# A change to a kernel

A Trainium2 kernel in raw Bass. Each change is traced through the code before it is run; then its result is given, and at the end why.

## The inputs

From the reference program:

~~~python
D_MODEL = 1024
BATCH = 1
SEQ = 512
DEPTH = 1
D_MIX = D_MODEL
D_A = D_MIX // 2
D_B = D_MIX - D_A
N_HEADS_A = 8
HEAD_DIM_A = D_A // N_HEADS_A
N_GROUPS_B = 8
GROUP_DIM_B = D_B // N_GROUPS_B
CHUNK = 128
CONV_WIDTH = 31
D_IN = 2 * D_A + 2 * D_B
D_FF = -(-8 * D_MODEL // (3 * 256)) * 256
N_MOD = 6
EPS = 1e-6
DEPTH_2 = 2
HEAD_DIM = 64
FOX_HEADS = 8
NSA_HEADS = 8
NSA_KV_GROUPS = 2
NSA_GROUP_SIZE = NSA_HEADS // NSA_KV_GROUPS
CMP_BLOCK = 32
CMP_STRIDE = 16
SLC_BLOCK = 64
N_SELECT = 16
WINDOW = 512
Q_BLOCK = 128
POOL_WINDOWS = (2, 4, 8, 16)
POOL_GROUP = D_MODEL // len(POOL_WINDOWS)
FFN_HIDDEN = -(-8 * D_MODEL // (3 * 256)) * 256
RMS_EPS = 1e-6
NEG_INF = -1e30
BIG = 1e30
N_EVEN = (DEPTH_2 + 1) // 2
N_ODD = DEPTH_2 // 2
MIX_WIDTH = (FOX_HEADS + NSA_HEADS) * HEAD_DIM
KV_DIM = NSA_KV_GROUPS * HEAD_DIM
IN_COLS = sum(IN_SIZES)
_drawn_inputs = setup_inputs
def setup_inputs(seed=0):
    out = dict(first_inputs(seed))
    for name, value in second_inputs(seed + 1).items():
        if name != "x":
            out[name + "_2"] = value
    return out
def setup_inputs(seed=0):
    import zlib
    import numpy as np
    out = dict(_drawn_inputs(seed))
    spreads = {}
    factors = {'b_in': 4.644, 'a_ln_g': 4.483, 'a_ln_b': 8.0, 'b_conv_b': 4.27, 'b_gn_b': 6.684}
    for name, (base, spread) in spreads.items():
        noise = np.random.default_rng([zlib.crc32(name.encode()), seed]).standard_normal(out[name].shape)
        drawn = base * np.exp(spread * noise) if base else spread * noise
        out[name] = __import__('jax').numpy.asarray(drawn.astype(out[name].dtype))
    for name, factor in factors.items():
        out[name] = (out[name] * factor).astype(out[name].dtype)
    return out
~~~

## The kernel

This version passes the check below. Parts that the changes do not touch are left out, as marked.

~~~python
from contextlib import ExitStack
import numpy as np
import concourse.bass as bass
from concourse import mybir
F32 = mybir.dt.float32
F32R = mybir.dt.float32r
ALU = mybir.AluOpType
ACT = mybir.ActivationFunctionType
P = 128
S = 512
D = 1024
C = D // P
TC = S // P
DA = D // 2
CA = DA // P
HA = 8
GB = 8
TAPS = 31
FF = 2816
CF = FF // P
KH = CF // 2
NH = 8
DH = 64
NCMP = (S // 16) - 1
CMPB = 32
DVE_TAPS = 8
EPS = 1e-6
NEG = -1e30
_SIZES = [("c", 8), ("ada_b", 64), ("norm1", 8), ("norm2", 8), ("normf", 8), ("b_in", 16), ("gn_g", 4),
          ("gn_b", 4), ("conv_b", 4), ("conv_w", 4 * TAPS), ("on_a", 4), ("on_b", 4), ("norm_g2", 64),
          ("pool_s", 8)]
COL = {}
# ... lines 33 to 36 left out
NVEC = _at
ADA_N = 8
ADA_A = 2 * C
ADA_B = (ADA_N - 2) * C
R_P1 = ADA_A // 4
G = {"w_out": 2, "ffi0": 11, "ffo0": 4, "att5": 2, "att6": 4, "att_out": 2, "ffi1": 11, "ffo1": 4,
# ... lines 43 to 50 left out
def build_program(nc, xT, vec, ada_w, w_in, w_out, ffi, ffo, ln_rows, ws, bs, att_w, att_out, bf, pe, w1, w2,
                  pool_w, f2i, f2o, outT):
    ctx = ExitStack()
    with ctx:
        def sb(name, shape, dt=F32):
            return ctx.enter_context(nc.sbuf_tensor(name, shape, dt))
        def sem(name):
            return ctx.enter_context(nc.semaphore(name))
        RAW = [sb(f"raw{i}", [P, KH * P]) for i in range(4)]
        WH = [sb(f"w_hi{i}", [P, KH * P], F32R) for i in range(2)]
        WL = [sb(f"w_lo{i}", [P, KH * P], F32R) for i in range(2)]
        X = sb("x_res", [P, C, S])
        HH = sb("h_hi", [P, C, S], F32R)
        HL = sb("h_lo", [P, C, S], F32R)
        TMP = sb("tmp", [P, 2, S])
        TMP2 = sb("tmp2", [P, 2, S])
        VEC = sb("vec_sb", [P, NVEC])
        MOD = sb("mod", [P, 64])
        GS = sb("gs", [P, 3, C])
        PG = sb("pool_gs", [P, C])
        CACT = sb("c_act", [P, C])
        IDN = sb("ident", [P, P])
        ONE = sb("ones", [P, P])
        STAT = sb("stat", [P, 16])
        NHALF = sb("nhalf", [P, 4])
        ACC = TMP2[:, 0, :]
        DG = TMP2[:, 1, :]
        LX, LA, LE, NG = TMP[0:NH, 0, :], TMP[0:NH, 1, :], TMP2[0:NH, 0, :], TMP2[0:3 * NH, 1, :]
        PS = [ctx.enter_context(nc.psum_tensor(f"bank{i}", [P, S], F32)) for i in range(8)]
        NS, RB = PS[6], PS[7]
        with ExitStack() as life:
            def lb(name, shape, dt=F32):
                return life.enter_context(nc.sbuf_tensor(name, shape, dt))
            U = lb("u_act", [P, CA, S])
            V = lb("v_act", [P, CA, S])
            Y = lb("y_pad", [P, CA, S + TAPS - 1])
            SIG = lb("sig", [P, S])
            CV = lb("conv", [P, CA, S])
            VT = lb("v_tok", [P, TC, DA])
            LNR = lb("ln_rows_sb", [P, 2, DA])
            WS = lb("ws_sb", [P, HA, P])
            BS = lb("bs_sb", [P, CA, P])
            YA = V
            GD = lb("gd", [P, P])
            GSEL = lb("gsel", [P, 2])
            SELG = lb("selg", [GB, CA, P])
            BN = lb("bn", [P, TC, 6])
            MV = lb("mv", [P, TC, 2])
            R32 = lb("r32", [P, 3, 32])
            AAC = lb("ada_acc", [P, ADA_N, D])
            AWB = lb("ada_w", [P, 4, D])
            R8 = SIG[0:GB, :]
        with ExitStack() as life:
            def lb2(name, shape, dt=F32):
                return life.enter_context(nc.sbuf_tensor(name, shape, dt))
            with ExitStack() as sub:
                W1B = sub.enter_context(nc.sbuf_tensor("w1b", [P, 2, CMPB, P], F32))
            AH = lb2("ao_hi", [P, C, S], F32R)
            AL = lb2("ao_lo", [P, C, S], F32R)
            W2B = lb2("w2b", [P, 2, P])
            PEB = lb2("peb", [P, 2, CMPB])
            BF = lb2("bf_sb", [NH, 1])
            LF = lb2("log_f_sum", [NH, S])
            CTK = lb2("c_tok", [P, TC, NH])
            GT = lb2("g_tok", [P, TC, 3 * NH])
            with ExitStack() as sub:
                KE = sub.enter_context(nc.sbuf_tensor("ke", [P, 2, NCMP, CMPB], F32))
            FB = lb2("fox_bias", [P, 2, 10 * P])
            G1 = lb2("g1", [P, 2, NCMP])
            KCF = lb2("kcf", [P, 2, NCMP])
            VCT = lb2("vct", [NCMP, P])
            KS = lb2("k_slc", [P, S])
            KW = lb2("k_win", [P, S])
            VF = lb2("vf", [P, S])
            VST = lb2("v_slc_tok", [P, TC, P])
            VWT = lb2("v_win_tok", [P, TC, P])
            FQ = lb2("fq", [P, S])
            FK = lb2("fk", [P, S])
            NQ = lb2("nq", [P, S])
            FVT = lb2("fv_tok", [P, TC, P])
            CSEL = lb2("c_sel", [NH, 2, S])
            DM = lb2("dist", [P, S])
            DC = lb2("dist_cmp", [P, TC, NCMP])
            CM = lb2("mask_cmp", [P, TC, NCMP])
            ALB = lb2("alibi", [P, 2, S])
            CLB = lb2("alibi_cmp", [P, 2, TC, NCMP])
            SL = lb2("slopes", [P, NH])
            CTS = lb2("c_tok_it", [P, TC, 2])
            GTS = lb2("g_it", [P, TC, 2, 4])
            SC = lb2("scores", [P, 8, S])
            PT = lb2("p_t", [P, 3, S])
            AST = lb2("att_stat", [P, 3, 32])
        with ExitStack() as life:
            def lb3(name, shape, dt=F32):
                return life.enter_context(nc.sbuf_tensor(name, shape, dt))
            FH = lb3("hid_hi", [P, CF, S], F32R)
            FL = lb3("hid_lo", [P, CF, S], F32R)
            M = lb3("m_out", [P, C, S])
        with ExitStack() as life:
            PUT = life.enter_context(nc.sbuf_tensor("pool_u", [P, C, S], F32))
            PCS = life.enter_context(nc.sbuf_tensor("pool_cs", [P, 2, S + 16], F32))
            PINV = life.enter_context(nc.sbuf_tensor("pool_inv", [P, 4, S], F32))
            PIN = life.enter_context(nc.sbuf_tensor("pool_in", [P, C, S], F32))
            PTM = life.enter_context(nc.sbuf_tensor("pool_tmp", [P, 2, S], F32))
# ... lines 155 to 180 left out
            def __init__(self, count, at, n_acc_):
                self.count = count
                self.sq, self.used, self.acc, self.t, self.hi, self.lo = at
                self.acc_end = at[2] + n_acc_
# ... lines 185 to 193 left out
        def split_hi(n, par, s, kc, rnd, first=False):
            nc.scalar.wait_ge(ld[s], 16 * (rnd + 1))
            if not first:
                nc.scalar.wait_ge(mm, n - 1)
            nc.scalar.activation(WH[par][:, 0:kc * P], RAW[s][:, 0:kc * P], ACT.Copy).then_inc(whi, 1)
        def split_lo(n, par, s, kc):
            nc.vector.wait_ge(whi, n + 1)
            nc.vector.tensor_tensor(WL[par][:, 0:kc * P], RAW[s][:, 0:kc * P],
                                    WH[par][:, 0:kc * P].bitcast(F32), ALU.subtract).then_inc(wlo, 1)
        def groups(eng, count, uniform, body):
            n = count if uniform else count - 1
            if n:
                with eng.Fori(0, n) as g:
                    body(g, False)
            if not uniform:
                body(count - 1, True)
        def follow(name):
            return {"w_out": (C, ROUND["ffi0"]), "ffi0": (KH, ROUND["ffo0"]), "ffo0": (C, ROUND["att5"]),
                    "att5": (C, ROUND["att6"]), "att6": (C, ROUND["att_out"]), "att_out": (C, ROUND["ffi1"]),
                    "ffi1": (KH, ROUND["ffo1"]), "ffo1": None, "ffi2": (KH, ROUND["ffo2"]), "ffo2": None}[name]
        def kc_of(name):
            return KH if name.startswith("ffo") else C
        def phase_splits(name, eng, step, evac):
            kc, nxt = kc_of(name), follow(name)
            uniform = nxt is not None and nxt[0] == kc
            def body(g, last):
                for t in range(4):
                    n = N0[name] + 4 * g + t
                    if t < 2:
                        step(n + 2, t % 2, t + 2, kc, ROUND[name] + g)
                    elif not last:
                        step(n + 2, t % 2, t - 2, kc, ROUND[name] + g + 1)
                    elif nxt is not None:
                        step(n + 2, t % 2, t - 2, nxt[0], nxt[1])
                    evac(g, t)
            groups(eng, G[name], uniform, body)
        def act_step(n, par, s, kc, rnd):
            split_hi(n, par, s, kc, rnd)
        def dve_step(n, par, s, kc, rnd):
            split_lo(n, par, s, kc)
        def block(n, par, kc, hi, lo, k0, bank, start, stop, ready=None):
            pe_ = nc.tensor
            pe_.wait_ge(wlo, n + 1)
            for k in range(kc):
                if ready is not None:
                    pe_.wait_ge(n_lo, ready + k + 1)
                w_h, w_l = WH[par][:, k * P:(k + 1) * P], WL[par][:, k * P:(k + 1) * P]
                pe_.matmul(bank[:, :], w_h, hi[:, k0 + k, :], start=start and k == 0, stop=False)
                pe_.matmul(bank[:, :], w_h, lo[:, k0 + k, :], start=False, stop=False)
                last = pe_.matmul(bank[:, :], w_l, hi[:, k0 + k, :], start=False, stop=stop and k == kc - 1)
            last.then_inc(mm, 1)
        def pe_phase(name, hi, lo, ready):
            with nc.tensor.Fori(0, G[name]) as g:
                for t in range(4):
                    nc.tensor.wait_ge(ev[t % 2], O0[name] // 2 + 2 * g + t // 2)
                    block(N0[name] + 4 * g + t, t % 2, C, hi, lo, 0, PS[t % 2], True, True,
                          ready if t == 0 else None)
        def pe_down(name, hid_ready):
            with nc.tensor.Fori(0, G[name]) as g:
                for t in range(4):
                    if t % 2 == 0:
                        nc.tensor.wait_ge(ev[t // 2], O0[name] // 2 + g)
                    nc.tensor.wait_ge(hid_ready, KH * (t % 2 + 1))
                    block(N0[name] + 4 * g + t, t % 2, KH, FH, FL, KH * (t % 2), PS[t // 2],
                          t % 2 == 0, t % 2 == 1)
        def pe_sum(nj_):
            nc.tensor.wait_ge(n_acc, nj_.acc_end)
            for i in range(TC):
                m = nc.tensor.matmul(NS[:, i:i + 1], ACC[:, i * P:(i + 1) * P], ONE[:, 0:1], start=True, stop=True)
            m.then_inc(n_used, 1)
        def pe_bcast(nj_):
            nc.tensor.wait_ge(n_dg, nj_.count)
            nc.tensor.matmul(RB[:, :], ONE[:, :], DG, start=True, stop=True).then_inc(n_rb, 1)
        def dve_diag(nj_, width):
            nc.vector.wait_ge(n_used, nj_.used + 1)
            nc.vector.tensor_scalar(STAT[:, 0:4], NS[:, 0:4], 1.0 / width, EPS, ALU.mult, ALU.add).then_inc(n_ms, 1)
            nc.vector.wait_ge(n_rs, nj_.count)
            nc.vector.tensor_tensor(DG.rearrange("p (i t) -> p i t", i=TC),
                                    IDN[:, :].rearrange("p (i t) -> p i t", i=1).to_broadcast([P, TC, P]),
                                    STAT[:, 4:8].rearrange("p (i t) -> p i t", t=1).to_broadcast([P, TC, P]),
                                    ALU.mult).then_inc(n_dg, 1)
        def pool_rsqrt(nj_):
            nc.gpsimd.wait_ge(n_ms, nj_.count)
            nc.gpsimd.tensor_tensor(STAT[:, 4:8], STAT[:, 0:4], NHALF[:, 0:4], ALU.pow).then_inc(n_rs, 1)
        def sq_p1(k):
            return (U if k < CA else V)[:, k % CA, :]
        def sq_m(k):
            return M[:, k, :]
        def act_squares(nj_, K, src, ready, dst):
            for k in range(K):
                ready(k)
                nc.scalar.activation(dst(k), src(k), ACT.Square).then_inc(n_sq, 1)
        def pool_sum(nj_, K, sq):
            nc.gpsimd.wait_ge(n_sq, nj_.sq + 1)
            for k in range(1, K):
                nc.gpsimd.wait_ge(n_sq, nj_.sq + k + 1)
                if k > 1:
                    nc.gpsimd.wait_ge(n_acc, nj_.acc + k - 1)
                nc.gpsimd.tensor_tensor(ACC, sq(k), sq(0) if k == 1 else ACC, ALU.add).then_inc(n_acc, 1)
        def act_parts(nj_, K, k0=0, shift=None):
            for k in range(K):
                nc.scalar.wait_ge(n_t, nj_.t + k + 1)
                if shift is None:
                    nc.scalar.activation(HH[:, k0 + k, :], TMP[:, k % 2, :], ACT.Copy).then_inc(n_hi, 1)
                else:
                    nc.scalar.activation(HH[:, k0 + k, :], TMP[:, k % 2, :], ACT.Identity,
                                         bias=shift(k)).then_inc(n_hi, 1)
        def dve_parts(nj_, K, src, gain, k0=0, shift=None):
            nc.vector.wait_ge(n_rb, nj_.count)
            def low(k):
                nc.vector.wait_ge(n_hi, nj_.hi + k + 1)
                hi = HH[:, k0 + k, :].bitcast(F32)
                if shift is None:
                    nc.vector.tensor_tensor(HL[:, k0 + k, :], TMP[:, k % 2, :], hi, ALU.subtract).then_inc(n_lo, 1)
                else:
                    nc.vector.scalar_tensor_tensor(HL[:, k0 + k, :], TMP[:, k % 2, :], shift(k), hi, ALU.add,
                                                   ALU.subtract).then_inc(n_lo, 1)
# ... lines 311 to 318 left out
        def vcol(name, k):
            return VEC[:, COL[name] + k:COL[name] + k + 1]
        def dve_clear_acc(nj_):
            nc.vector.memset(ACC, 0.0).then_inc(n_acc, 1)
        def dve_gated(nj_, name, m, b, gate0):
            cnt = O0[name] // 2
            nc.vector.wait_ge(mm, m[1])
            nc.vector.scalar_tensor_tensor(X[:, bass.ds(m[0], 1), :], PS[b][:, :].rearrange("p (a s) -> p a s", a=1),
                                           MOD[:, bass.ds(gate0 + m[0], 1)], X[:, bass.ds(m[0], 1), :],
                                           ALU.mult, ALU.add).then_inc(ev[b], 1)
            nc.vector.wait_ge(n_sq, nj_.sq + m[0] + 1)
            nc.vector.wait_ge(n_acc, nj_.acc + m[0] + 1)
            nc.vector.tensor_tensor(ACC, ACC, TMP[:, b, :], ALU.add).then_inc(n_acc, 1)
        def act_gated(nj_, name, m, b, half):
            nc.scalar.wait_ge(ev[b], O0[name] // 2 + half + 1)
            nc.scalar.activation(TMP[:, b:b + 1, :], X[:, bass.ds(m, 1), :], ACT.Square).then_inc(n_sq, 1)
        def act_m(nj_, name, m, b, done, gain, sqscale=None):
            nc.scalar.wait_ge(mm, done)
            nc.scalar.activation(M[:, bass.ds(m, 1), :], PS[b][:, :].rearrange("p (a s) -> p a s", a=1), ACT.Copy,
                                 scale=gain)
            nc.scalar.wait_ge(n_acc, nj_.acc + m)
            if sqscale is None:
                nc.scalar.activation(TMP[:, b, :], PS[b][:, :], ACT.Square).then_inc(ev[b], 1)
            else:
                nc.scalar.activation(TMP[:, b, :], PS[b][:, :], ACT.Square, scale=sqscale).then_inc(ev[b], 1)
        def dve_m(nj_, name, m, b, half):
            nc.vector.wait_ge(ev[b], O0[name] // 2 + half + 1)
            nc.vector.wait_ge(n_acc, nj_.acc + m + 1)
            nc.vector.tensor_tensor(ACC, ACC, TMP[:, b, :], ALU.add).then_inc(n_acc, 1)
        def dve_add_normed(nj_, xs):
            nc.vector.wait_ge(n_rb, nj_.count)
            def add(k):
                nc.vector.wait_ge(n_t, nj_.t + k + 1)
                nc.vector.tensor_tensor(X[:, k, :], X[:, k, :], TMP[:, k % 2, :], ALU.add).then_inc(xs, 1)
            for k in range(C):
                if k >= 2:
                    nc.vector.wait_ge(xs, k - 1)
                nc.vector.tensor_tensor(TMP[:, k % 2, :], M[:, k, :], RB[:, :], ALU.mult).then_inc(n_t, 1)
                if k >= 1:
                    add(k - 1)
            add(C - 1)
        ff = [{k: sem(f"ffn{j}_{k}") for k in ("hid_hi", "hid_lo")} for j in range(3)]
        xs = [sem(f"x_renewed{j}") for j in range(5)]
        def act_ffi(name, s, g, t):
            j, o = 2 * g + t // 2, O0[name] // 2 + 2 * g + t // 2
            if t % 2 == 0:
                nc.scalar.wait_ge(mm, N0[name] + 4 * g + t + 1)
                nc.scalar.activation(TMP[:, t // 2, :], PS[0][:, :], ACT.Silu).then_inc(ev[0], 1)
            else:
                nc.scalar.wait_ge(ev[1], o + 1)
                nc.scalar.activation(FH[:, bass.ds(j, 1), :], TMP2[:, t // 2:t // 2 + 1, :],
                                     ACT.Copy).then_inc(s["hid_hi"], 1)
        def dve_ffi(name, s, g, t):
            j, o = 2 * g + t // 2, O0[name] // 2 + 2 * g + t // 2
            if t % 2 == 1:
                nc.vector.wait_ge(mm, N0[name] + 4 * g + t + 1)
                nc.vector.wait_ge(ev[0], o + 1)
                nc.vector.wait_ge(wlo, N0[name] + 4 * g + t + 2)
                nc.vector.tensor_tensor(TMP2[:, t // 2, :], TMP[:, t // 2, :], PS[1][:, :],
                                        ALU.mult).then_inc(ev[1], 1)
                nc.vector.wait_ge(s["hid_hi"], j + 1)
                nc.vector.tensor_tensor(FL[:, bass.ds(j, 1), :], TMP2[:, t // 2:t // 2 + 1, :],
                                        FH[:, bass.ds(j, 1), :].bitcast(F32), ALU.subtract).then_inc(s["hid_lo"], 1)
        j1 = {k: sem("p1_" + k) for k in (
            "vt", "vtc", "bn", "bna", "msv", "rsv", "ln1", "ln", "conv", "gm", "xc", "sq", "var", "v32", "sd", "rc",
# ... lines 384 to 387 left out
        a6 = {k: sem("a6_" + k) for k in (
            "csel", "cb", "fb", "fbm", "stg", "fvt", "fvc", "qk", "sc", "ex", "cm", "mx", "rc", "rg", "nm",
            "tr", "pt", "pv", "of", "oh", "ol")}
        p10 = {k: sem("p10_" + k) for k in ("u", "z", "cs", "d", "e", "in", "inv")}
        KIND = ("fox", "cmp", "slc", "win")
        def item(x):
            g, j = divmod(x, 4)
            i, half = divmod(g, 2)
            return KIND[j], i, half, (NCMP if j == 1 else (i + 1) * P)
        def foff(i):
            return (0, P, 3 * P, 6 * P)[i]
# ... lines 399 to 402 left out
            def load(s, src, width):
                sp.dma_start(RAW[s][:, 0:width], src).then_inc(ld[s], 16)
            def ada_block(i):
                return ada_w[bass.ds(i, 1), :, :].rearrange("a p n -> (a p) n")
# ... lines 407 to 413 left out
            def load_ada(i, src):
                sp.dma_start(AWB[:, i % 4, :], src).then_inc(ld_ada[i % 4], 16)
# ... lines 416 to 437 left out
            def stream(name, src, width, base=0, first=0):
                with sp.Fori(first, G[name]) as g:
                    for s in range(4):
                        sp.wait_ge(wlo, N0[name] + 4 * g + s - 3)
                        load(s, src[bass.ds(base + 4 * g + s, 1), :, :].rearrange("a p n -> (a p) n"), width)
# ... lines 443 to 463 left out
        def _(pool):
            cnt = [0]
            def chain(ins):
                cnt[0] += 1
                ins.then_inc(pool_chain, 1)
                pool.wait_ge(pool_chain, cnt[0])
# ... lines 470 to 490 left out
            with pool.Fori(0, ADA_N - 2) as j:
                acc = AAC[:, bass.ds(2 + j, 1), :].rearrange("p a n -> p (a n)")
                for k in range(C):
# ... lines 494 to 496 left out
                    pool.sem_inc(wait_held, 1)
                    pool.tensor_tensor(acc, AWB[:, k % 4, :], acc, ALU.add).then_inc(ada_used, 1)
            pool.wait_ge(ld_ws, 16)
            pool.affine_select(out=WS[:, :, :], in_=WS[:, :, :], compare_op=ALU.is_ge, fill=0.0, base=0,
# ... lines 501 to 557 left out
        def _(pe_):
            def ada_sums(j, bank, sem_, count):
                pe_.wait_ge(sem_, count)
                for k in range(C):
                    m = pe_.matmul(bank[:, C * j + k:C * j + k + 1], AAC[:, j, k * P:(k + 1) * P], ONE[:, 0:1],
                                   start=True, stop=True)
                m.then_inc(ada_sum, 1)
# ... lines 565 to 584 left out
            for c in range(CA):
                pe_.wait_ge(j1["conv"], TAPS * (c + 1))
                if c >= 2:
                    pe_.wait_ge(j1["xc"], c - 1)
                pe_.matmul(PS[4 + c % 2][:, :], GD[:, :], CV[:, c, :], start=True, stop=True).then_inc(j1["gm"], 1)
            for c in range(CA):
                pe_.wait_ge(j1["sq"], c + 1)
# ... lines 592 to 613 left out
            for c in range(CA):
                if c >= 2:
                    pe_.wait_ge(j1["gx"], c - 1)
                pe_.matmul(PS[4 + c % 2][:, :], SELG[:, c, :], R8[:, :], start=True, stop=True).then_inc(j1["gb"], 1)
            pe_sum(nj["na"])
            pe_bcast(nj["na"])
# ... lines 620 to 636 left out
            pe_bcast(nj["q0"])
            def lin(name, g, t, ready=None):
                pe_.wait_ge(ev[t % 2], O0[name] // 2 + 2 * g + t // 2)
                block(N0[name] + 4 * g + t, t % 2, C, HH, HL, 0, PS[t % 2], True, True, ready)
# ... lines 641 to 661 left out
            for kv in range(2):
                pe_.wait_ge(a5["g1"], kv + 1)
                pe_.matmul(PS[2 + kv][:, 64:64 + NCMP], W2B[:, kv, :], G1[:, kv, :], start=True,
                           stop=True).then_inc(a5["kc2"], 1)
            def v_turn(dst, bank, wait_for, cnt, done, src):
                pe_.wait_ge(wait_for, cnt)
                for i in range(TC):
                    m = pe_.transpose(bank[:, i * P:(i + 1) * P], src[:, i * P:(i + 1) * P], IDN[:, :])
                m.then_inc(done, 1)
            pe_.wait_ge(a5["ctc"], 2)
            v_turn(VST, PS[4], ev[1], O0["att5"] // 2 + 3, a5["vt"], VF)
            lin("att5", 1, 2)
            lin("att5", 1, 3)
            pe_.wait_ge(a5["kcf"], 2)
            pe_.transpose(PS[2][0:NCMP, P:2 * P], KCF[:, 1, :], IDN[:, :]).then_inc(a5["vct"], 1)
            v_turn(VWT, PS[5], ev[1], O0["att5"] // 2 + 4, a5["vt"], VF)
            with pe_.Fori(0, 4) as it:
                for t in range(4):
                    lin("att6", it, t)
                for half in range(2):
                    pe_.wait_ge(a6["csel"], 2 * it + half + 1)
                    pe_.matmul(PS[2 + half][:, :], ONE[0:NH, :], CSEL[:, half, :], start=True,
                               stop=True).then_inc(a6["cb"], 1)
                pe_.wait_ge(ev[0], O0["att6"] // 2 + 2 * it + 2)
                for i in range(TC):
                    m = pe_.transpose(PS[4][:, i * P:(i + 1) * P], VF[:, i * P:(i + 1) * P], IDN[:, :])
                m.then_inc(a6["fvt"], 1)
                pe_.wait_ge(ev[1], O0["att6"] // 2 + 2 * it + 2)
                pe_.wait_ge(a6["fbm"], 8 * it + 8)
                def qk(x):
                    kind, i, half, L = item(x)
                    if x >= 2:
                        pe_.wait_ge(a6["sc"], 32 * it + x - 1)
                    q = slice(64 * half, 64 * half + 64)
                    lhs = (FQ if kind == "fox" else NQ)[q, i * P:(i + 1) * P]
                    rhs = {"fox": FK[q, 0:L], "cmp": KCF[q, 0, :], "slc": KS[q, 0:L], "win": KW[q, 0:L]}[kind]
                    pe_.matmul(PS[2 + x % 2][:, 0:L], lhs, rhs, start=True, stop=True).then_inc(a6["qk"], 1)
                def turn(x):
                    kind, i, half, L = item(x)
                    pe_.wait_ge(a6["nm"], 32 * it + x + 1)
                    if x >= 2:
                        pe_.wait_ge(a6["pt"], 32 * it + x - 1)
                    elif x == 0:
                        pe_.wait_ge(a6["fvc"], it + 1)
                    bank = PS[4 + x % 2]
                    if kind == "cmp":
                        m = pe_.transpose(bank[0:NCMP, 0:P], SC[:, x % 8, 0:NCMP], IDN[:, :])
                    else:
                        for j in range(i + 1):
                            m = pe_.transpose(bank[:, j * P:(j + 1) * P], SC[:, x % 8, j * P:(j + 1) * P], IDN[:, :])
                    m.then_inc(a6["tr"], 1)
                def pv(x):
                    kind, i, half, L = item(x)
                    pe_.wait_ge(a6["pt"], 32 * it + x + 1)
                    q = slice(64 * half, 64 * half + 64)
                    bank = PS[6] if kind == "fox" else PS[7]
                    dst = bank[q, i * P:(i + 1) * P]
                    if kind == "cmp":
                        m = pe_.matmul(dst, VCT[:, q], PT[0:NCMP, x % 3, 0:P], start=True, stop=False,
                                       skip_group_check=True)
                    else:
                        vt = {"fox": FVT, "slc": VST, "win": VWT}[kind]
                        for j in range(i + 1):
                            m = pe_.matmul(dst, vt[:, j, q], PT[:, x % 3, j * P:(j + 1) * P],
                                           start=(kind == "fox" and j == 0),
                                           stop=(kind != "slc" and j == i), skip_group_check=True)
                    m.then_inc(a6["pv"], 1)
                for g in range(9):
                    a, b = 4 * g, 4 * g - 4
                    if g < 8:
                        qk(a)
                        qk(a + 1)
                    if g > 0:
                        turn(b)
                    if g < 8:
                        qk(a + 2)
                    if g > 0:
                        turn(b + 1)
                        pv(b)
                    if g < 8:
                        qk(a + 3)
                    if g > 0:
                        turn(b + 2)
                        pv(b + 1)
                        turn(b + 3)
                        pv(b + 2)
                        pv(b + 3)
            with pe_.Fori(0, G["att_out"]) as g:
                for t in range(4):
                    if t == 0:
                        pe_.wait_ge(a6["ol"], 8)
# ... lines 753 to 785 left out
        def _(act):
# ... lines 787 to 793 left out
            for n in range(16):
# ... lines 795 to 800 left out
                if n < 8:
                    if n % 2:
                        if c >= 1:
                            act.wait_ge(ev[0], c + 1)
                        act.activation(SIG[:, :], PS[1][:, :], ACT.Sigmoid, bias=vcol("b_in", n)).then_inc(ev[1], 1)
                elif n < 12:
                    act.activation(V[:, n - 8, :], PS[b][:, :], ACT.Gelu, bias=vcol("b_in", n)).then_inc(ev[b], 1)
                else:
                    act.activation(U[:, n - 12, :], PS[b][:, :], ACT.Gelu, bias=vcol("b_in", n)).then_inc(ev[b], 1)
                for i in range(3 * n, 3 * n + 3):
                    act.wait_ge(ld_ada[i % 4], 16 * (i // 4 + 1))
# ... lines 812 to 841 left out
            def evac5(g, t):
                act.wait_ge(mm, N0["att5"] + 4 * g + t + 1)
                bank, b = PS[t % 2], t % 2
                if (g, t) == (0, 0):
                    act.wait_ge(ld_att, 16 * 7)
                    act.activation(LX, bank[0:NH, :], ACT.Identity, bias=BF[:, 0:1]).then_inc(ev[b], 1)
                    act.wait_ge(a5["abs"], 1)
                    act.activation(LE, LA, ACT.Exp, scale=-1.0).then_inc(a5["ex"], 1)
                    act.wait_ge(a5["ex"], 1)
                    act.activation(LA, LE, ACT.Ln, bias=1.0).then_inc(a5["lnx"], 1)
                elif (g, t) == (0, 1):
                    act.activation(NG, bank[0:3 * NH, :], ACT.Sigmoid).then_inc(ev[b], 1)
                elif (g, t) == (1, 0):
                    act.activation(KS[:, :], bank[:, :], ACT.Copy).then_inc(ev[b], 1)
                elif (g, t) == (1, 1):
                    act.activation(VF[:, :], bank[:, :], ACT.Copy).then_inc(ev[b], 1)
                    for kv in range(2):
                        act.wait_ge(a5["hc"], kv + 1)
                        act.activation(G1[:, kv, :], PS[2 + kv][:, 0:NCMP], ACT.Gelu_apprx_tanh).then_inc(a5["g1"], 1)
                    for kv in range(2):
                        act.wait_ge(a5["kc2"], kv + 1)
                        act.activation(KCF[:, kv, :], PS[2 + kv][:, 64:64 + NCMP], ACT.Copy).then_inc(a5["kcf"], 1)
                    act.wait_ge(a5["vt"], 1)
                    act.activation(VST[:, :, :], PS[4][:, :].rearrange("p (a b) -> p a b", a=TC), ACT.Copy).then_inc(a5["vtc"], 1)
                elif (g, t) == (1, 2):
                    act.activation(KW[:, :], bank[:, :], ACT.Copy).then_inc(ev[b], 1)
                elif (g, t) == (1, 3):
                    act.activation(VF[:, :], bank[:, :], ACT.Copy).then_inc(ev[b], 1)
                    act.wait_ge(a5["vct"], 1)
                    act.activation(VCT[:, :], PS[2][0:NCMP, P:2 * P], ACT.Copy).then_inc(a5["vctc"], 1)
                    act.wait_ge(a5["vt"], 2)
                    act.activation(VWT[:, :, :], PS[5][:, :].rearrange("p (a b) -> p a b", a=TC), ACT.Copy).then_inc(a5["vtc"], 1)
            for g in range(2):
                for t in range(4):
                    split_hi(N0["att5"] + 4 * g + t + 2, t % 2, (t + 2) % 4, C, ROUND["att5"] + g + (t >= 2))
                    evac5(g, t)
            def heads(it):
                for half in range(2):
                    act.wait_ge(a6["cb"], 2 * it + half + 1)
                    for i in range(TC):
                        act.activation(FB[:, half, foff(i):foff(i) + (i + 1) * P], PS[2 + half][:, 0:(i + 1) * P],
                                       ACT.Identity, bias=CTS[:, i, half:half + 1], scale=-1.0).then_inc(a6["fb"], 1)
                act.wait_ge(a6["fvt"], it + 1)
                act.activation(FVT[:, :, :], PS[4][:, :].rearrange("p (a b) -> p a b", a=TC), ACT.Copy).then_inc(a6["fvc"], 1)
                def exp(x):
                    kind, i, half, L = item(x)
                    act.wait_ge(a6["sc"], 32 * it + x + 1)
                    if kind == "cmp":
                        act.activation(SC[:, x % 8, 0:L], SC[:, x % 8, 0:L], ACT.Exp, scale=-1.0,
                                       bias=AST[:, 0, x:x + 1]).then_inc(a6["ex"], 1)
                    else:
                        act.activation(SC[:, x % 8, 0:L], SC[:, x % 8, 0:L], ACT.Exp, scale=-1.0,
                                       bias=AST[:, 0, x:x + 1], accum_out=AST[:, 1, x:x + 1]).then_inc(a6["ex"], 1)
                def take(x):
                    kind, i, half, L = item(x)
                    act.wait_ge(a6["tr"], 32 * it + x + 1)
                    if x >= 3:
                        act.wait_ge(a6["pv"], 32 * it + x - 2)
                    if kind == "cmp":
                        act.activation(PT[0:NCMP, x % 3, 0:P], PS[4 + x % 2][0:NCMP, 0:P], ACT.Copy).then_inc(a6["pt"], 1)
                    else:
                        act.activation(PT[:, x % 3, 0:L], PS[4 + x % 2][:, 0:L], ACT.Copy).then_inc(a6["pt"], 1)
                for g in range(9):
                    for j in range(4):
                        if g < 8:
                            exp(4 * g + j)
                        if g > 0:
                            take(4 * g - 4 + j)
                act.wait_ge(a6["pv"], 32 * it + 32)
                act.activation(AH[:, bass.ds(it, 1), :], PS[6][:, :].rearrange("p (a s) -> p a s", a=1),
                               ACT.Copy).then_inc(a6["oh"], 1)
                act.activation(AH[:, bass.ds(it + 4, 1), :], PS[7][:, :].rearrange("p (a s) -> p a s", a=1),
                               ACT.Copy).then_inc(a6["oh"], 1)
            def evac6(g, t):
                act.wait_ge(mm, N0["att6"] + 4 * g + t + 1)
                bank, b = PS[t % 2], t % 2
                dst = (FQ, FK, VF, NQ)[t]
                act.activation(dst[:, :], bank[:, :], ACT.Copy, scale=(1.0, 0.125)[t in (0, 3)]).then_inc(ev[b], 1)
                if t == 3:
                    heads(g)
            phase_splits("att6", act, act_step, evac6)
            def m_phase(name, r, norm_col):
                if name.startswith("ffo"):
                    phase_splits(name, act, act_step, lambda g, t: act_m(
                        nj[r], name, 2 * g + t // 2, t // 2, N0[name] + 4 * g + t + 1,
                        VEC[:, bass.ds(COL["norm_g2"] + norm_col + 2 * g + t // 2, 1)]) if t % 2 else None)
                else:
                    phase_splits(name, act, act_step, lambda g, t: act_m(
                        nj[r], name, 4 * g + t, t % 2, N0[name] + 4 * g + t + 1,
                        VEC[:, bass.ds(COL["norm_g2"] + norm_col + 4 * g + t, 1)]))
# ... lines 932 to 953 left out
        def _(dve):
# ... lines 955 to 957 left out
            for i in range(ADA_A):
# ... lines 959 to 962 left out
                dve.scalar_tensor_tensor(AAC[:, j, :], RAW[i % 4][:, 0:D], CACT[:, k:k + 1], AAC[:, j, :], ALU.mult,
                                         ALU.add).then_inc(raw_used, 1)
                if i == ADA_A - 4:
                    dve.wait_ge(const_ready, 1)
# ... lines 967 to 969 left out
            dve.wait_ge(ada_sum, 2)
            dve.tensor_tensor(MOD[:, 0:16], PS[5][:, 0:16], VEC[:, COL["ada_b"]:COL["ada_b"] + 16], ALU.add).then_inc(mod_ready, 1)
            dve.wait_ge(mod_ready, 2)
            def gain(slot, scale0, norm):
                return dve.scalar_tensor_tensor(GS[:, slot, :], MOD[:, scale0:scale0 + C], 1.0,
                                                VEC[:, COL[norm]:COL[norm] + C], ALU.add, ALU.mult)
# ... lines 976 to 980 left out
            def tap():
                c, k = taps[done[0]]
                w = VEC[:, COL["conv_w"] + TAPS * c + k:COL["conv_w"] + TAPS * c + k + 1]
                if k == 0:
                    ins = dve.tensor_scalar(CV[:, c, :], Y[:, c, 0:S], w, vcol("conv_b", c), ALU.mult, ALU.add)
                else:
                    dve.wait_ge(j1["conv"], done[0])
                    ins = dve.scalar_tensor_tensor(CV[:, c, :], Y[:, c, k:k + S], w, CV[:, c, :], ALU.mult, ALU.add)
                ins.then_inc(j1["conv"], 1)
                done[0] += 1
            for n in range(16):
# ... lines 992 to 995 left out
                if n < 8 and n % 2:
# ... lines 997 to 999 left out
                    dve.scalar_tensor_tensor(Y[:, c, TAPS - 1:], PS[0][:, :], vcol("b_in", n - 1), SIG[:, :],
                                             ALU.add, ALU.mult).then_inc(ev[0], 1)
                    dve.wait_ge(ev[0], c + 2)
                if n >= 1:
# ... lines 1004 to 1014 left out
            dve.wait_ge(j1["bna"], TC)
            dve.tensor_scalar(STAT[:, 8:12], MV[:, :, 1], EPS, None, ALU.add).then_inc(j1["msv"], 1)
            for c in range(CA):
                dve.wait_ge(j1["gm"], c + 1)
# ... lines 1019 to 1024 left out
            for i in range(TC):
                dve.wait_ge(j1["ln1"], i + 1)
                dve.scalar_tensor_tensor(VT[:, i, :], VT[:, i, :], STAT[:, 12 + i:13 + i], LNR[:, 1, :], ALU.mult,
                                         ALU.add).then_inc(j1["ln"], 1)
            dve.wait_ge(j1["var"], CA)
            dve.tensor_scalar(R32[:, 0, :], NS[:, 0:32], EPS, None, ALU.add).then_inc(j1["v32"], 1)
            dve.wait_ge(j1["sd"], 1)
            dve.reciprocal(R32[:, 2, :], R32[:, 1, :]).then_inc(j1["rc"], 1)
            dve.wait_ge(ada_sum, ADA_N)
            dve.tensor_tensor(MOD[:, 16:64], PS[0][:, 16:64], VEC[:, COL["ada_b"] + 16:COL["ada_b"] + 64], ALU.add).then_inc(mod_ready, 1)
            dve.tensor_tensor(PG[:, :], VEC[:, COL["pool_s"]:COL["pool_s"] + C],
                              VEC[:, COL["norm_g2"] + 40:COL["norm_g2"] + 48], ALU.mult).then_inc(mod_ready, 1)
# ... lines 1037 to 1042 left out
            for c in range(CA):
                dve.wait_ge(j1["sp"], c + 1)
                dve.tensor_tensor(YA[:, c, :].rearrange("p (i t) -> p i t", i=TC),
                                  PS[2 + c % 2][:, :].rearrange("p (i t) -> p i t", i=TC),
                                  BS[:, c:c + 1, :].to_broadcast([P, TC, P]), ALU.add).then_inc(j1["ya1"], 1)
                dve.wait_ge(j1["ya1"], c + 1)
                dve.tensor_tensor(YA[:, c, :], YA[:, c, :], U[:, c, :], ALU.mult).then_inc(j1["ya"], 1)
# ... lines 1050 to 1070 left out
            for k in range(C):
# ... lines 1072 to 1075 left out
                dve.wait_ge(n_t, nj["nf"].t + k + 1)
                dve.tensor_scalar(X[:, k, :], TMP[:, k % 2, :], MOD[:, 48 + k:49 + k], None, ALU.add).then_inc(xs[0], 1)
            dve_diag(nj["q0"], D)
            dve.wait_ge(xs[0], C)
            dve_parts(nj["q0"], C, lambda k: X[:, k, :], lambda k: vcol("norm_g2", k))
            def evac5(g, t):
                done_n = N0["att5"] + 4 * g + t + 1
                if (g, t) == (0, 0):
                    dve.wait_ge(ev[0], O0["att5"] // 2 + 1)
                    dve.scalar_tensor_tensor(LA, LX, -1.0, LX, ALU.mult, ALU.max).then_inc(a5["abs"], 1)
                    dve.memset(LF[:, :], 1.0).then_inc(a5["lf"], 1)
                    dve.wait_ge(a5["lnx"], 1)
                    dve.scalar_tensor_tensor(LE, LX, 0.0, LA, ALU.min, ALU.subtract).then_inc(a5["lf"], 1)
                    dve.wait_ge(a5["lf"], 2)
                    dve.tensor_tensor_scan(LF[:, :], ONES_ROW, LE, 0.0, ALU.mult, ALU.add).then_inc(a5["cs"], 1)
                elif t in (2, 3) and g == 0:
                    kv = t - 2
                    dve.wait_ge(mm, done_n)
                    dve.wait_ge(ld_att, 16 * 7)
                    src = PS[t % 2][:, :].rearrange("p (n j) -> p n j", j=16)
                    pe_v = PEB[:, kv:kv + 1, :]
                    dve.tensor_tensor(KE[:, kv, :, 0:16], src[:, 0:NCMP, :], pe_v[:, :, 0:16].to_broadcast([P, NCMP, 16]),
                                      ALU.add)
                    dve.tensor_tensor(KE[:, kv, :, 16:32], src[:, 1:NCMP + 1, :],
                                      pe_v[:, :, 16:32].to_broadcast([P, NCMP, 16]), ALU.add).then_inc(ev[t % 2], 1)
                    if kv == 0:
                        dve.wait_ge(a5["ct"], 1)
                        dve.tensor_copy(CTK[:, :, :], PS[4][:, :].rearrange("p (i t) -> p i t", i=TC)[:, :, 0:NH]).then_inc(a5["ctc"], 1)
                        dve.wait_ge(a5["ngt"], 1)
                        dve.tensor_copy(GT[:, :, :], PS[5][:, :].rearrange("p (i t) -> p i t", i=TC)[:, :, 0:3 * NH]).then_inc(a5["ctc"], 1)
            ONES_ROW = ONE[0:NH, 0:1].to_broadcast([NH, S])
# ... lines 1107 to 1113 left out
            def heads(it):
                def score(x):
                    kind, i, half, L = item(x)
                    dve.wait_ge(a6["qk"], 32 * it + x + 1)
                    if x == 0:
                        dve.wait_ge(a6["fbm"], 8 * it + 8)
                    if x >= 8:
                        dve.wait_ge(a6["tr"], 32 * it + x - 7)
                    bias = {"fox": FB[:, half, foff(i):foff(i) + L] if kind == "fox" else None,
                            "cmp": CLB[:, half, i, :]}.get(kind, ALB[:, half, S - L:S])
                    dve.sem_inc(wait_held, 1)
                    dve.tensor_tensor_reduce(SC[:, x % 8, 0:L], PS[2 + x % 2][:, 0:L], bias, -1.0, 3.0e38, ALU.add,
                                             ALU.min, AST[:, 0, x:x + 1]).then_inc(a6["sc"], 1)
                def stats(g):
                    x = 4 * g + 1
                    dve.wait_ge(a6["ex"], 32 * it + x + 1)
                    i = item(x)[1]
                    dve.tensor_tensor_reduce(SC[:, x % 8, 0:NCMP], SC[:, x % 8, 0:NCMP], CM[:, i, :], 1.0, 0.0,
                                             ALU.mult, ALU.add, AST[:, 1, x:x + 1]).then_inc(a6["cm"], 1)
                    dve.wait_ge(a6["ex"], 32 * it + 4 * g + 4)
                    dve.wait_ge(a6["cm"], 8 * it + g + 1)
                    cols = slice(4 * g, 4 * g + 4)
                    dve.tensor_scalar(AST[:, 1, cols], AST[:, 1, cols], 1e-30, None, ALU.max).then_inc(a6["mx"], 1)
                    dve.wait_ge(a6["mx"], 8 * it + g + 1)
                    dve.reciprocal(AST[:, 2, cols], AST[:, 1, cols]).then_inc(a6["rc"], 1)
                    dve.wait_ge(a6["rc"], 8 * it + g + 1)
                def norm(x):
                    kind, i, half, L = item(x)
                    sc = SC[:, x % 8, 0:L]
                    dve.tensor_scalar(sc, sc, AST[:, 2, x:x + 1], GTS[:, i, half, x % 4:x % 4 + 1], ALU.mult,
                                      ALU.mult).then_inc(a6["nm"], 1)
                for g in range(9):
                    for j in range(4):
                        if g < 8:
                            score(4 * g + j)
                        if g > 0:
                            if j == 0:
                                stats(g - 1)
                            norm(4 * g - 4 + j)
                for b in range(2):
                    dve.wait_ge(a6["oh"], 2 * it + b + 1)
                    dve.tensor_tensor(AL[:, bass.ds(it + 4 * b, 1), :], PS[6 + b][:, :].rearrange("p (a s) -> p a s", a=1),
                                      AH[:, bass.ds(it + 4 * b, 1), :].bitcast(F32), ALU.subtract).then_inc(a6["ol"], 1)
            def evac6(g, t):
                if t == 0:
                    for half in range(2):
                        h = 2 * g + half
                        dve.tensor_scalar(CSEL[:, half, :], LF[:, :], IDN[0:NH, bass.ds(h, 1)], None, ALU.mult).then_inc(a6["csel"], 1)
                    dve.tensor_copy(CTS[:, :, :], CTK[:, :, bass.ds(2 * g, 2)]).then_inc(a6["stg"], 1)
                    for half in range(2):
                        h = g + 4 * half
                        dve.tensor_copy(GTS[:, :, half, 1:4], GT[:, :, bass.ds(3 * h, 3)]).then_inc(a6["stg"], 1)
                        dve.tensor_scalar(ALB[:, half, :], DM[:, :], SL[:, bass.ds(h, 1)], None, ALU.mult).then_inc(a6["stg"], 1)
                        dve.tensor_scalar(CLB[:, half, :, :], DC[:, :, :], SL[:, bass.ds(h, 1)], None, ALU.mult).then_inc(a6["stg"], 1)
                    dve.wait_ge(a6["stg"], 7 * g + 7)
                if t == 3:
                    heads(g)
            phase_splits("att6", dve, dve_step, evac6)
            def m_phase(name, r):
                dve_clear_acc(nj[r])
                if name.startswith("ffo"):
                    phase_splits(name, dve, dve_step, lambda g, t: dve_m(nj[r], name, 2 * g + t // 2, t // 2, g) if t % 2 else None)
                else:
                    phase_splits(name, dve, dve_step, lambda g, t: dve_m(nj[r], name, 4 * g + t, t % 2, 2 * g + t // 2))
# ... lines 1178 to 1198 left out
            for k in range(C):
# ... lines 1200 to 1203 left out
                dve.tensor_tensor_scan(PCS[:, k % 2, 16:], ONE[:, 0:1].to_broadcast([P, S]), PUT[:, k, :], 0.0,
                                       ALU.mult, ALU.add).then_inc(p10["cs"], 1)
                dve.wait_ge(p10["cs"], k + 1)
                dve.tensor_tensor(PTM[:, k % 2, :], PCS[:, k % 2, 16:], PCS[:, k % 2, 16 - w:16 - w + S], ALU.subtract).then_inc(p10["e"], 1)
# ... lines 1208 to 1228 left out
def _blocks(w):
    k, m = w.shape
    return w.reshape(k // P, P, m // P, P).transpose(2, 1, 0, 3).reshape(m // P, P, k)
def _down(w):
    return w.reshape(2, KH, P, C, P).transpose(3, 0, 2, 1, 4).reshape(2 * C, P, KH * P)
def _cols(v):
    return v.reshape(-1, P).T
# ... lines 1236 to 1275 left out
def kernel(**inputs):
    import concourse.bacc as bacc
    from concourse.bass_utils import run_bass_kernel_spmd
    nc = bacc.Bacc("TRN2", target_bir_lowering=False, num_devices=1)
    arrays = {f"in_{k}": v for k, v in _layout({k: np.asarray(v) for k, v in inputs.items()}).items()}
    args = [nc.dram_tensor(k, v.shape, mybir.dt.from_np(v.dtype), kind="ExternalInput").ap()
            for k, v in arrays.items()]
    out = nc.dram_tensor("out_T", (P, C, S), F32, kind="ExternalOutput").ap()
    build_program(nc, *args, out)
    r = run_bass_kernel_spmd(nc, [arrays], core_ids=[0])
    got = r.results[0]["out_T"]
    return np.ascontiguousarray(got.transpose(1, 0, 2).reshape(D, S).T).reshape(1, S, D)
~~~

## The check

Each version is built for the chip and then run in the instruction-level simulator with its race detector on. The run must end, and the outputs must be finite and agree with the reference within bounds. A version can fail by a data race, a semaphore race, a deadlock, NaN or inf, wrong values, a read of memory that it has not written, or a refusal by the build. The simulator fills memory that was never written with NaN and refuses most reads of bytes that still belong to an earlier tile. The race detector takes semaphore waits and drains, with what follows from them, as order. Queue order serves between TensorE's matmuls and transposes, except in the row-tile case below; on another engine it does not order a compute instruction's write after an earlier compute instruction's read, whatever the distance. It also counts as data races, when nothing orders them, two engines on one PSUM bank and 32-partition quadrant, reads included; two matmuls from different row tiles of one tiling mode into one bank and quadrant; and two Pool instructions in which different Q7 cores both read or both write the same 16 partitions, the cores being counted from each operand's start partition. A wait on an engine's compute instruction covers its earlier compute instructions. Most reads of SBUF or PSUM bytes last written under another tensor's name are refused, padding included.

## Change 1, to the kernel above

~~~diff
--- before.py
+++ after.py
@@ -676,12 +676,14 @@
             pe_.transpose(PS[2][0:NCMP, P:2 * P], KCF[:, 1, :], IDN[:, :]).then_inc(a5["vct"], 1)
             v_turn(VWT, PS[5], ev[1], O0["att5"] // 2 + 4, a5["vt"], VF)
             with pe_.Fori(0, 4) as it:
-                for t in range(4):
-                    lin("att6", it, t)
+                lin("att6", it, 0)
+                lin("att6", it, 1)
                 for half in range(2):
                     pe_.wait_ge(a6["csel"], 2 * it + half + 1)
                     pe_.matmul(PS[2 + half][:, :], ONE[0:NH, :], CSEL[:, half, :], start=True,
                                stop=True).then_inc(a6["cb"], 1)
+                lin("att6", it, 2)
+                lin("att6", it, 3)
                 pe_.wait_ge(ev[0], O0["att6"] // 2 + 2 * it + 2)
                 for i in range(TC):
                     m = pe_.transpose(PS[4][:, i * P:(i + 1) * P], VF[:, i * P:(i + 1) * P], IDN[:, :])
@@ -690,12 +692,12 @@
                 pe_.wait_ge(a6["fbm"], 8 * it + 8)
                 def qk(x):
                     kind, i, half, L = item(x)
-                    if x >= 2:
-                        pe_.wait_ge(a6["sc"], 32 * it + x - 1)
+                    if x >= 4:
+                        pe_.wait_ge(a6["sc"], 32 * it + x - 3)
                     q = slice(64 * half, 64 * half + 64)
                     lhs = (FQ if kind == "fox" else NQ)[q, i * P:(i + 1) * P]
                     rhs = {"fox": FK[q, 0:L], "cmp": KCF[q, 0, :], "slc": KS[q, 0:L], "win": KW[q, 0:L]}[kind]
-                    pe_.matmul(PS[2 + x % 2][:, 0:L], lhs, rhs, start=True, stop=True).then_inc(a6["qk"], 1)
+                    pe_.matmul(PS[x % 4][:, 0:L], lhs, rhs, start=True, stop=True).then_inc(a6["qk"], 1)
                 def turn(x):
                     kind, i, half, L = item(x)
                     pe_.wait_ge(a6["nm"], 32 * it + x + 1)
@@ -729,18 +731,12 @@
                 for g in range(9):
                     a, b = 4 * g, 4 * g - 4
                     if g < 8:
-                        qk(a)
-                        qk(a + 1)
+                        for x in range(a, a + 4):
+                            qk(x)
                     if g > 0:
                         turn(b)
-                    if g < 8:
-                        qk(a + 2)
-                    if g > 0:
                         turn(b + 1)
                         pv(b)
-                    if g < 8:
-                        qk(a + 3)
-                    if g > 0:
                         turn(b + 2)
                         pv(b + 1)
                         turn(b + 3)
@@ -875,12 +871,13 @@
                 for t in range(4):
                     split_hi(N0["att5"] + 4 * g + t + 2, t % 2, (t + 2) % 4, C, ROUND["att5"] + g + (t >= 2))
                     evac5(g, t)
-            def heads(it):
+            def fox_bias(it):
                 for half in range(2):
                     act.wait_ge(a6["cb"], 2 * it + half + 1)
                     for i in range(TC):
                         act.activation(FB[:, half, foff(i):foff(i) + (i + 1) * P], PS[2 + half][:, 0:(i + 1) * P],
                                        ACT.Identity, bias=CTS[:, i, half:half + 1], scale=-1.0).then_inc(a6["fb"], 1)
+            def heads(it):
                 act.wait_ge(a6["fvt"], it + 1)
                 act.activation(FVT[:, :, :], PS[4][:, :].rearrange("p (a b) -> p a b", a=TC), ACT.Copy).then_inc(a6["fvc"], 1)
                 def exp(x):
@@ -917,6 +914,8 @@
                 bank, b = PS[t % 2], t % 2
                 dst = (FQ, FK, VF, NQ)[t]
                 act.activation(dst[:, :], bank[:, :], ACT.Copy, scale=(1.0, 0.125)[t in (0, 3)]).then_inc(ev[b], 1)
+                if t == 1:
+                    fox_bias(g)
                 if t == 3:
                     heads(g)
             phase_splits("att6", act, act_step, evac6)
@@ -1122,7 +1121,7 @@
                     bias = {"fox": FB[:, half, foff(i):foff(i) + L] if kind == "fox" else None,
                             "cmp": CLB[:, half, i, :]}.get(kind, ALB[:, half, S - L:S])
                     dve.sem_inc(wait_held, 1)
-                    dve.tensor_tensor_reduce(SC[:, x % 8, 0:L], PS[2 + x % 2][:, 0:L], bias, -1.0, 3.0e38, ALU.add,
+                    dve.tensor_tensor_reduce(SC[:, x % 8, 0:L], PS[x % 4][:, 0:L], bias, -1.0, 3.0e38, ALU.add,
                                              ALU.min, AST[:, 0, x:x + 1]).then_inc(a6["sc"], 1)
                 def stats(g):
                     x = 4 * g + 1
@@ -1143,23 +1142,26 @@
                     dve.tensor_scalar(sc, sc, AST[:, 2, x:x + 1], GTS[:, i, half, x % 4:x % 4 + 1], ALU.mult,
                                       ALU.mult).then_inc(a6["nm"], 1)
                 for g in range(9):
-                    for j in range(4):
+                    a, b = 4 * g, 4 * g - 4
+                    if g > 0:
+                        stats(g - 1)
+                    for j in (0, 2):
+                        if g > 0:
+                            norm(b + j)
+                            norm(b + j + 1)
                         if g < 8:
-                            score(4 * g + j)
-                        if g > 0:
-                            if j == 0:
-                                stats(g - 1)
-                            norm(4 * g - 4 + j)
+                            score(a + j)
+                            score(a + j + 1)
                 for b in range(2):
                     dve.wait_ge(a6["oh"], 2 * it + b + 1)
                     dve.tensor_tensor(AL[:, bass.ds(it + 4 * b, 1), :], PS[6 + b][:, :].rearrange("p (a s) -> p a s", a=1),
                                       AH[:, bass.ds(it + 4 * b, 1), :].bitcast(F32), ALU.subtract).then_inc(a6["ol"], 1)
             def evac6(g, t):
                 if t == 0:
+                    dve.tensor_copy(CTS[:, :, :], CTK[:, :, bass.ds(2 * g, 2)]).then_inc(a6["stg"], 1)
                     for half in range(2):
                         h = 2 * g + half
                         dve.tensor_scalar(CSEL[:, half, :], LF[:, :], IDN[0:NH, bass.ds(h, 1)], None, ALU.mult).then_inc(a6["csel"], 1)
-                    dve.tensor_copy(CTS[:, :, :], CTK[:, :, bass.ds(2 * g, 2)]).then_inc(a6["stg"], 1)
                     for half in range(2):
                         h = g + 4 * half
                         dve.tensor_copy(GTS[:, :, half, 1:4], GT[:, :, bass.ds(3 * h, 3)]).then_inc(a6["stg"], 1)
~~~

### Trace

1. Hunks in order.
- PE `att6` loop: the two CSEL broadcasts (`cb`, into PS[2], PS[3]) move from after `lin` 3 to between `lin` 1 and `lin` 2.
- `qk`: bank goes from `PS[2 + x % 2]` to `PS[x % 4]`; the reuse wait goes from `sc >= 32it+x-1` for x>=2 to `sc >= 32it+x-3` for x>=4.
- PE group order: four `qk` first, then the turns and `pv` of the previous group.
- ACT: the FB writes leave `heads` for `fox_bias`, called at t==1.
- DVE `score` reads `PS[x % 4]`.
- DVE group order: stats, norm pair, score pair, norm pair, score pair.
- DVE `evac6`: the CTS copy moves ahead of CSEL.

2. Is PS[2] free for `cb` in trip 0? Its last earlier reader is ACT's `VCT` copy of `PS[2][0:NCMP, P:2 * P]`, in `evac5(1,3)`. Formerly `lin` 2 waited for `ev[0]` from `evac6(0,0)`, which covered it; that wait now comes after `cb`. `lin` 0 and 1 wait `ev` = O0//2, and ACT gives the last such increment with the VF copy, before the VCT copy. Their `wlo` waits need the splits for N0 and N0+1, which ACT does before `evac5(1,3)`. So neither covers it. The `csel` wait remains. DVE increments `csel` in `evac6(0,0)`, after `step(n + 2, ...)`, that is `split_lo(N0+2)`, which waits `whi >= N0+3`. ACT's `split_hi(N0+2)` is issued in att6 t=0, after the VCT copy. A wait on an engine's compute instruction covers its earlier compute instructions, so VCT copy → whi → DVE csel → PE is ordered. The same chain covers the PS[3] readers on ACT (G1, KCF). Closed by `nc.vector.wait_ge(whi, n + 1)`.

3. Is PS[2]/PS[3] free for `cb` in trip it+1? The last readers are score(30) and score(31) of trip it. PE's `turn(31)` waits `nm >= 32it+32`; DVE's norm(31) in group 8 follows every score. Closed by the `nm` wait. PS[0] and PS[1], now read by score(28) and score(29), are next written by `lin` 0 and 1 of trip it+1; their `ev` waits say nothing about scores, but the same `nm` wait precedes them in PE's stream. After the last trip `att_out` is covered by it too, with `ol >= 8` besides.

4. First `qk` of a trip. qk(0) writes PS[0], last read by ACT's evacuation of `lin` 2 (VF); PE has waited `ev[0] >= O0//2+2it+2`. qk(1) writes PS[1], last read for NQ; PE has waited `ev[1] >= O0//2+2it+2`. qk(2) and qk(3) write PS[2], PS[3], read by ACT in `fox_bias`. PE waits `fbm >= 8it+8`, but the Pool lines that give `fbm` are left out. A printed line closes it without them: `ev[1]` at 2it+2 is ACT's t=3 copy, and `fox_bias` was issued at t==1, earlier on ACT. That wait covers its reads.

5. Reuse inside a trip. x=4: bank 0, waits `sc >= 32it+1`, so score(0) is done. x=17: bank 1, waits 32it+14, score(13). x=31: bank 3, waits 32it+28, score(27). Each previous user of the bank is x-4, so the count is exact. Row tiles: x=0 uses rows 0-63, x=4 rows 64-127 in the same bank; the `sc` wait stands between them, through score(0), which waited for qk(0). Within four consecutive items half is constant and the banks differ. `score` reads the bank that `qk` wrote, by the same expression.

6. Does the new order deadlock? Group 0: PE qk(0..3); DVE score(0..3); ACT exp(0..3). Group 1: PE qk(4..7) need scores 0..3, all issued. DVE stats(0) needs `ex` up to 4, given by ACT. Then norm(0), norm(1), score(4), score(5), norm(2), norm(3), score(6), score(7). PE turn(0), turn(1) need nm 1, 2. ACT goes exp(4), take(0), exp(5), take(1), exp(6), take(2), exp(7), take(3). pv(0) needs take(0), after exp(4), which needs score(4), already available since qk(4) precedes the turns. turn(2) needs pt 1; take(3) needs pv(0).

7. Middle, g=4: score(16) waits `tr >= 32it+9`, turn(8), in PE group 3, whose norms DVE did in its group 3. score(19) waits turn(11), which needs take(9), ACT group 3. qk(16..19) come after pv(11), which needs take(11), issued after exp(15); exp(15) needs score(15), of DVE group 3. No edge points forward. Group 8 has only stats(7), norm(28..31), turns and pv, and ACT's takes. No cycle.

8. Cycle around `fox_bias`? ACT at t=1 does split_hi(N0+4it+3), needing mm of block 1, then evacuates, then waits `cb`. PE after `lin` 1 waits `csel`; DVE's `evac6(it,0)` needs only ACT's t=0 split, which needs block 0. Then `lin` 2 needs ev[0] from t=0 and wlo from DVE's t=0 split; `lin` 3 needs ev[1] from t=1 and the t=1 split, both issued before ACT blocks. Nothing ACT waits for stands behind it.

9. CTS: `fox_bias` reads it as bias sooner. ACT waits `cb >= 2it+1`; PE's matmul waited `csel >= 2it+1`; the CTS copy precedes that CSEL instruction on DVE, so it is covered. With the copy left after CSEL it would not be; the move matters. The overwrite in trip it+1: DVE has waited for `ex`, and the FB activations precede the exps on ACT. CTK was written by DVE itself; PE waited `ctc >= 2` before att6, and DVE's `whi` wait for N0+2 follows block N0 through `mm`. `stg` stays at seven per trip.

10. FB in trip it+1 is written before the new `lin` 2. Its readers were the fox scores of trip it; `cb` of it+1 follows turn(31), hence norm(31), hence all scores. Pool's masking of FB also precedes those scores through `x == 0`'s `fbm` wait. Whether the unseen Pool lines wait on anything else is not shown; the `fb` count stays eight per trip.

11. Same-engine DVE hazards. stats(g-1) now precedes score(4g); it waits `ex` for the group, then `cm`, `mx`, `rc`. norm(b+1) rereads the cmp slot after the `cm` wait. score(a+j) writes SC slot (x%8) after `tr` of x-8; for x<8 in trip it+1 the `qk` wait follows turn(31) of trip it. AST columns differ between score and stats. `x`, `a`, `b` are rebound harmlessly.

12. CSEL is rewritten in trip it+1 after DVE waited for `qk` counts that follow `cb`. Operands are legal: fp32 PSUM reads of at most 512 columns, one PSUM input in `score`. PS[0..3] are all [P, S].

13. No fault is found. The riskiest accesses are `cb` into PS[2] in trip 0, closed by the `whi` wait behind `csel`, and qk(2) into PS[2], closed by the `ev[1]` wait now that `fox_bias` comes before the t=3 copy. The forecast is a pass, with the left-out Pool lines as the residual doubt.

Verdict before the run: it passes the check (chance of passing: 90 in 100).

### Result

The version passed the check.

## Why change 1 passed

A near version failed with a data race:

~~~text
RaceCondition: Single-core race (core 0)
READ(c_tok_it) without proper synchronization with prior op WRITE(c_tok_it) which is DVE instruction #464, but this READ is only synchronized with DVE instructions through #462.
Prior Instruction I-6036 : DVE TensorCopy out=[dt.float32@c_tok_it_set:[[8, 128], [1, 8]]] in=[dt.float32@c_tok_set:R[DVE_tmp_6037][[32, 128], [8, 4], [1, 2]]]  update:S[a6_stg]++1
Current Instruction I-4222 : ACT Activation wait:S[a6_cb]>=R[Activation_tmp_4219] out=[dt.float32@fox_bias_set:[[2560, 128], [1, 128]]] in=[dt.float32@bank2_set:[[512, 128], [1, 128]], dt.float32@c_tok_it_set:[[8, 128], [1, 1]], -1, 0] func=ActivationFunctionType.Identity  update:S[a6_fb]++1
~~~

From that version to this one:

~~~diff
--- before.py
+++ after.py
@@ -1159,8 +1159,8 @@
             def evac6(g, t):
                 if t == 0:
+                    dve.tensor_copy(CTS[:, :, :], CTK[:, :, bass.ds(2 * g, 2)]).then_inc(a6["stg"], 1)
                     for half in range(2):
                         h = 2 * g + half
                         dve.tensor_scalar(CSEL[:, half, :], LF[:, :], IDN[0:NH, bass.ds(h, 1)], None, ALU.mult).then_inc(a6["csel"], 1)
-                    dve.tensor_copy(CTS[:, :, :], CTK[:, :, bass.ds(2 * g, 2)]).then_inc(a6["stg"], 1)
                     for half in range(2):
                         h = g + 4 * half
~~~

The tightest place is `CTS`. `fox_bias` now runs at t == 1, and its activations take `bias=CTS[:, i, half:half + 1]` behind only `act.wait_ge(a6["cb"], 2 * it + half + 1)`. That leads to the broadcast matmul, whose `pe_.wait_ge(a6["csel"], 2 * it + half + 1)` leads to the DVE write of `CSEL`. By the check's rule, a wait on an engine's compute instruction covers its earlier compute instructions and no later ones. Here the `CTS` copy stands before both `CSEL` writes, so `csel` carries it to ACT.

In the near version the copy followed them. Its message names the pair: the DVE TensorCopy into `c_tok_it`, #464, and the ACT Activation waiting on `a6_cb`, synchronized with DVE only through #462. #462 is likely the `CSEL` write of half 0.

The same late copy is safe in the kernel before the change. There the broadcasts follow `lin("att6", it, 3)`, whose `pe_.wait_ge(wlo, n + 1)` needs the DVE split issued at t == 1, after the copy. The earlier broadcasts lost that cover, and moving the copy replaced it.

The banks hold as well: each `qk` from x = 4 on waits for the score four items back, and PE's `ev[1]` wait for the t == 3 copy covers the `fox_bias` reads.

The trace in hindsight. The forecast was right. Step 9 decided it: it follows `cb` and `csel` back to the copy and says "With the copy left after CSEL it would not be", which the near version's race confirms.

Step 5 is false in "Within four consecutive items half is constant": items 3 and 4 have halves 0 and 1. It holds for aligned groups 4g to 4g+3; the banks do differ.

Step 10 is false in "FB in trip it+1 is written before the new `lin` 2": only the `cb` matmuls precede it. `lin` 2 waits for `ev[0]` of t=0 and the t=0 split, so it may overlap the FB writes.

Steps 4 and 10 met left-out Pool lines for `fbm`. The pass settles that doubt for the simulator; on a chip, not run.

To carry over. When a consumer is moved earlier in a loop, list every operand it reads and check that the producer's write stands before the instruction whose increment the consumer still waits for, because a later write on the same engine is not covered.
